# A change to a kernel

A Trainium2 kernel in raw Bass for eight cores. Each change is traced through the code before it is run; then its result is given, and at the end why.

## The inputs

From the reference program:

~~~python
D_MODEL = 1024
BATCH = 8
SEQ = 2048
DEPTH = 1
DEC_BATCH = 128
DEC_SEQ = 4
PAST_LEN = 16384
PAGE_SIZE = 128
N_META = 16
POOL_WINDOWS = (2, 4, 8, 16)
N_POOL_GROUPS = len(POOL_WINDOWS)
POOL_W = D_MODEL // 2
POOL_GC = POOL_W // N_POOL_GROUPS
POOL_BUF = max(POOL_WINDOWS) - 1
CONV_W = D_MODEL - POOL_W
CONV_HEADS = 4
CONV_K = 3
CONV_BUF = CONV_K - 1
MIX_W = POOL_W + CONV_W
IN_W = POOL_W + 3 * CONV_W
D_FF = 4 * D_MODEL
EPS = 1e-6
kernel_name = "hymba_pool_shortconv_decode_step"
def setup_inputs(seed: int = 0) -> dict:
    key = jax.random.key(seed)
    ks = jax.random.split(key, 16)
    f32 = jnp.float32
    n = lambda k, s, sc: jax.random.normal(k, s, f32) * sc
    return {
        "x_prompt": n(ks[0], (BATCH, SEQ, D_MODEL), 1.0),
        "x_sample": n(ks[1], (DEC_BATCH, DEC_SEQ, D_MODEL), 1.0),
        "state_pool": n(ks[2], (DEPTH, DEC_BATCH, POOL_BUF, POOL_W), 1.0),
        "state_conv": n(ks[3], (DEPTH, DEC_BATCH, CONV_BUF, CONV_W), 1.0),
        "meta_tokens": n(ks[4], (N_META, D_MODEL), 1.0),
        "norm1_g": 1.0 + n(ks[5], (DEPTH, D_MODEL), 0.05),
        "w_in": n(ks[6], (DEPTH, D_MODEL, IN_W), D_MODEL ** -0.5),
        "pool_w": n(ks[7], (DEPTH, N_POOL_GROUPS, POOL_GC, POOL_GC), POOL_GC ** -0.5),
        "pool_scale": 1.0 + n(ks[8], (DEPTH, POOL_W), 0.1),
        "conv_w": n(ks[9], (DEPTH, CONV_K, CONV_W), CONV_K ** -0.5),
        "w_out": n(ks[10], (DEPTH, MIX_W, D_MODEL), MIX_W ** -0.5),
        "norm2_g": 1.0 + n(ks[11], (DEPTH, D_MODEL), 0.05),
        "w1": n(ks[12], (DEPTH, D_MODEL, D_FF), D_MODEL ** -0.5),
        "w2": n(ks[13], (DEPTH, D_FF, D_MODEL), D_FF ** -0.5),
        "final_g": 1.0 + n(ks[14], (D_MODEL,), 0.05),
    }
~~~

## The kernel

This version passes the check below. Parts that the changes do not touch are left out, as marked.

~~~python
import contextlib
import numpy as np
import concourse.bass as bass
import concourse.mybir as mybir
from concourse.bass_utils import run_bass_kernel_spmd
F32 = mybir.dt.float32
BF16 = mybir.dt.bfloat16
U8 = mybir.dt.uint8
ALU = mybir.AluOpType
AF = mybir.ActivationFunctionType
N_CORES = 8
D = 1024
SEQ = 2048
NMETA = 16
NSEQ_S = 16
TS = 4
NS = NSEQ_S * TS
EPS = 1e-6
POOL_WIN = (2, 4, 8, 16)
PROMPT_COLS = (448, 464, 464, 448, 224)
NG = len(PROMPT_COLS)
LAST = NG - 1
SKIP = tuple(NMETA if g == 0 else 0 for g in range(NG))
CSKIP = tuple(NMETA - 2 if g == 0 else 0 for g in range(NG))
SCOLS = tuple(NS if g == LAST else 0 for g in range(NG))
M_OUT = tuple(PROMPT_COLS[g] + SCOLS[g] for g in range(NG))
N_IN = tuple(SKIP[g] + M_OUT[g] for g in range(NG))
NB = max(N_IN)
H = 16
UL = H + max(PROMPT_COLS)
# ... lines 31 to 36 stand in the diff
        self.passed = {}
    def wait_ge(self, sem, count):
        if count > self.passed.get(id(sem), 0):
            self.queue.wait_ge(sem, count)
            self.passed[id(sem)] = count
def build_nc():
    nc = bass.Bass("TRN2", target_bir_lowering=False)
    def din(name, shape):
        return nc.dram_tensor(name, list(shape), F32, kind="ExternalInput").ap()
    def dout(name, shape):
        return nc.dram_tensor(name, list(shape), F32, kind="ExternalOutput").ap()
    xg = [din("x%d" % g, [4, 128, 2, N_IN[g]] if g < 2 else [128, 8, N_IN[g]]) for g in range(NG)]
    cst_d = din("cst", [128, 40])
    sp_d = din("sp", [128, 4, 240])
    sc_d = din("sc", [128, 4, 32])
    win0_d = din("win0", [4, 128, 2, 4, 128])
    win_d = din("win", [3, 4, 128, 8, 128])
# ... lines 54 to 60 stand in the diff
    nps = dout("nps", [128, 4, 240])
    ncs = dout("ncs", [128, 4, 32])
    TOTAL = 212736
    big = nc.alloc_sbuf_tensor("big", [128, TOTAL], U8)
    cur = [0]
    def carve(nbytes, dt, pattern=None, at=None, **kw):
        if at is None:
            off = cur[0]
            cur[0] += (nbytes + 63) // 64 * 64
        else:
            off = at
        assert off + nbytes <= TOTAL, (off, nbytes)
        v = big[:, off:off + nbytes].bitcast(dt)
        if pattern:
            v = v.rearrange(pattern, **kw)
        return v
# ... lines 77 to 80 left out
    H2_OFF, H2 = [], []
# ... lines 82 to 96 left out
    WIN = [carve(8 * 512 * 2, BF16, "p (c k e) -> p c k e", c=4, k=8) for _ in range(4)]
    WOUT_OFF = cur[0]
    WOUT = carve(8 * 1024 * 2, BF16, "p (k e) -> p k e", k=8)
    R2 = cur[0]
    UB = carve(4 * UL * 4, F32, "p (c n) -> p c n", c=4)
    UBS_OFF = cur[0]
    UBS = carve(4 * 304 * 4, F32, "p (c n) -> p c n", c=4)
    ZB = carve(4 * UL * 4, F32, "p (c n) -> p c n", c=4)
    ZBS = carve(4 * 96 * 4, F32, "p (c n) -> p c n", c=4)
    PT = [carve(UL * 4, F32) for _ in range(2)]
    R2_END = cur[0]
    MD_OFF = cur[0]
    MD = [carve(8 * NB * 2, BF16, "p (k n) -> p k n", k=8) for _ in range(2)]
    CV_OFF = cur[0]
    carve(4 * M_OUT[LAST] * 4, F32)
# ... lines 112 to 117 stand in the diff
    LO = carve(NB * 2, BF16)
    RS = carve(NB * 4, F32)
    PWF = carve(512 * 4, F32, "p (g c) -> p g c", g=4, at=H2_OFF[4])
    PWS = carve(512 * 2, BF16, "p (g c) -> p g c", g=4, at=H2_OFF[4] + 2048)
    CT = carve(4 * NB * 4, F32, "p (c n) -> p c n", c=4, at=H2_OFF[2])
    STG = [carve(4096, F32, "p (k n) -> p k n", k=2, at=o) for o in [X_OFF[2] + 4096 * j for j in range(3)] + [X_OFF[3] + 8192]]
    U1 = carve(4 * UL * 4, F32, "p (c n) -> p c n", c=4, at=X_OFF[3])
# ... lines 125 to 135 stand in the diff
    psall = nc.alloc_psum_tensor("psall", [128, 4096], F32).ap()
    PSP = [psall[:, i * 1024:(i + 1) * 1024].rearrange("p (t n) -> p t n", t=2) for i in range(4)]
    def ubuf(g):
        return U1 if g == 1 else UB
    def cvbuf(g, p):
# ... lines 141 to 146 stand in the diff
        return [(kind, g, p) for p in range(2)]
    ROUND = (two("u", 0) + two("u", 1) + two("c", 0) + two("h", 0) + [("c", 1, 0), ("b", 0, 0), ("c", 1, 1), ("b", 0, 1)] + two("h", 1) + four("o", 0)
             + two("b", 1) + four("o", 1) + two("u", 2) + two("c", 2) + two("h", 2) + two("b", 2) + two("u", 3) + two("c", 3) + two("h", 3) + two("b", 3)
             + four("o", 2) + two("u", 4) + two("c", 4) + two("h", 4) + four("o", 3) + two("b", 4) + four("f", 0) + four("o", 4) + four("f", 1))
# ... lines 151 to 159 stand in the diff
        return N_IN[v] if v < 5 else M_OUT[v % 5]
    def norm_dst(v, k):
        g = v % 5
        return H2[g][:, k:k + 1, :] if v < 5 else H2[g][:, k:k + 1, SKIP[g]:] if v < 10 else xcols(g, k, k + 1)
# ... lines 164 to 169 left out
    def tail_pair(p):
        return PSP[(p + 1) % 2]
    def tail_squares(half, p):
        return (CV0 if p == 0 else SQ[p % 2])[:, :, half * TM:half * TM + TM]
    SQUARE_V = (0, 5, 70, 74, 76, 80)
    with contextlib.ExitStack() as st:
        def sem(name):
            return st.enter_context(nc.semaphore(name))
        cst_in, pwf_in, sp_in, sc_in = sem("cst_in"), sem("pwf_in"), sem("sp_in"), sem("sc_in")
        x_in = [[sem("x%d_%d_in" % (g, j)) for j in range(4)] if g < 2 else sem("x%d_in" % g) for g in range(NG)]
        win0_in = [sem("win0_%d_in" % j) for j in range(4)]
# ... lines 181 to 187 stand in the diff
        cast_v, cast_a = sem("cast_v"), sem("cast_a")
        u_full, c_full, h_full, b_full, o_full = sem("u_full"), sem("c_full"), sem("h_full"), sem("b_full"), sem("o_full")
        f_full, d_full, t_full, stat_full, fold_full = sem("f_full"), sem("d_full"), sem("t_full"), sem("stat_full"), sem("fold_full")
# ... lines 191 to 196 stand in the diff
        stap = [sem("stap%d" % c) for c in range(4)]
        z_halo = [sem("z_halo%d" % c) for c in range(4)]
        pws_set, wout_folded = sem("pws_set"), sem("wout_folded")
        sq_done, sum_chain, hi_done, ln_done, rs_done, applied = sem("sq_done"), sem("sum_chain"), sem("hi_done"), sem("ln_done"), sem("rs_done"), sem("applied")
        t_added, t_sq, t_sum, t_gain_a, t_gain_p, t_ln, t_rs, t_scaled = (sem("t_added"), sem("t_sq"), sem("t_sum"), sem("t_gain_a"), sem("t_gain_p"),
                                                                          sem("t_ln"), sem("t_rs"), sem("t_scaled"))
        block = st.enter_context(nc.Block())
        def emptied(kind, g, p):
            if kind == "u":
                return (u_out_v, 2 * g + p + 1) if g < 2 else (u_out_a, 2 * (g - 2) + p + 1) if g < LAST else (us_out, p + 1)
            if kind == "c":
                return (c_out_v, 2 * g + p + 1) if g < 2 else (c_out_a, 2 * (g - 2) + p + 1) if g < LAST else (cs_out, p + 1)
            if kind == "h":
# ... lines 210 to 219 stand in the diff
            e.wait_ge(win_in[1][0], 16)
            queue.dma_start(out=PWF, in_=pwt_d).then_inc(pwf_in, 16)
            e.wait_ge(wout_in[1], 16)
            e.wait_ge(cast_v, 4)
# ... lines 224 to 226 left out
            e.wait_ge(pool_done, 6)
# ... lines 228 to 233 left out
            e.wait_ge(y_done, 8)
# ... lines 235 to 238 left out
            queue.dma_start(out=npp, in_=UB[:, :, L - 15:L]).then_inc(npp_out, 16)
            e.wait_ge(us_out, 2)
            e.wait_ge(sp_in, 16)
            queue.dma_start(out=nps, in_=UBS[:, :, 64:304]).then_inc(nps_out, 16)
            e.wait_ge(z_done, 10)
            queue.dma_start(out=ncp, in_=ZB[:, :, L - 2:L]).then_inc(ncp_out, 16)
            queue.dma_start(out=ncs, in_=ZBS[:, :, 64:96]).then_inc(ncs_out, 16)
            def store(g, j):
                e.wait_ge(applied, 8 * (8 + g) + 2 * j + 2)
# ... lines 248 to 253 left out
            for j in range(2):
                e.wait_ge(t_scaled, j + 1)
                queue.dma_start(out=yg[LAST][0, j], in_=OUT[0][:, 4 * j:4 * j + 4, :]).then_inc(y_out, 16)
            e.wait_ge(t_scaled, 3)
            queue.dma_start(out=yg[LAST][1, 0], in_=OUT[1][:, 0:4, :]).then_inc(y_out, 16)
            e.wait_ge(y_out, 16 * 20)
            e.wait_ge(npp_out, 16)
            e.wait_ge(nps_out, 16)
            e.wait_ge(ncp_out, 16)
            e.wait_ge(ncs_out, 16)
        @block.tensor
# ... lines 265 to 274 stand in the diff
            def gained(g, k):
                if g == 0:
                    e.wait_ge(gained_v, k + 1)
                elif k in (1, 4, 6):
# ... lines 279 to 281 left out
            def first_stat(j):
                e.wait_ge(first_sum, j + 1)
                ins = queue.matmul(out=PSP[3][:, 0, 0:N_IN[0]], lhsT=ONES32, rhs=SQ4[j][:, 0, 0:N_IN[0]], start=(j == 0), stop=(j == 3))
                if j == 3:
                    ins.then_inc(stat_full, 1)
            def u_step(g, j):
# ... lines 288 to 290 left out
                for c in range(4):
                    ps = claim("u", g, c // 2) if j == 0 and c % 2 == 0 else PSP[pair("u", g, c // 2)]
                    for k in (2 * j, 2 * j + 1):
                        gained(g, k)
                        ins = queue.matmul(out=ps[:, c % 2, 0:N_IN[g]], lhsT=WIN0K[:, k, c, :], rhs=H2[g][:, k, :], start=(k == 0), stop=(k == 7))
                    if j == 3 and c % 2 == 1:
                        ins.then_inc(u_full, 1)
            def stat(v):
# ... lines 299 to 302 left out
                else:
                    e.wait_ge(applied, 8 * (v - 4) + 8)
                queue.matmul(out=PSP[3][:, v % 2, 0:n], lhsT=ONES, rhs=HI[:, 0:n], start=True, stop=False)
                queue.matmul(out=PSP[3][:, v % 2, 0:n], lhsT=ONES, rhs=LO[:, 0:n], start=False, stop=True).then_inc(stat_full, 1)
            def fold(q):
# ... lines 308 to 313 left out
                for t in range(2):
                    ins = queue.matmul(out=PSP[3][:, t, :], lhsT=PWS[:, q, :], rhs=WOUT[:, q, t * 512:(t + 1) * 512], start=True, stop=True)
                ins.then_inc(fold_full, 1)
            def in_proj(kind, g, p, full, fold_at=None, stat_at=None):
# ... lines 318 to 320 left out
                ps = claim(kind, g, p)
                for t in range(2):
# ... lines 323 to 325 left out
                    for k in range(8):
                        if stat_at is not None and stat_at[0:2] == (t, k):
                            stat(stat_at[2])
                        if g >= 2:
                            e.wait_ge(applied, 8 * (g - 2) + k + 1)
                        ins = queue.matmul(out=ps[:, t, 0:n], lhsT=WIN0K[:, k, c, :] if q == 0 else WIN[q][:, c, k, :], rhs=H2[g][:, k, skip:],
# ... lines 332 to 334 left out
                ins.then_inc(full, 1)
            def mixed_chunk(g, k):
                if k == 0:
                    e.wait_ge(pool0_done, g + 1)
                    if g == LAST:
                        e.wait_ge(spool, 1)
                elif k < 4:
                    e.wait_ge(pool_done, 3 * g + k)
                    if g == LAST:
                        e.wait_ge(spool, (5, 10, 16)[k - 1])
                else:
                    e.wait_ge(y_done, 2 * g + (k - 4) // 2 + 1)
# ... lines 347 to 351 left out
            def out_proj(g, p, stat_at=None):
                n, m = M_OUT[g], MD[g % 2]
                order = (4, 5, 6, 7, 0, 1, 2, 3) if g == 0 else (4, 5, 0, 1, 2, 3, 6, 7)
                ps = claim("o", g, p)
                parts = (order[:6], order[6:]) if p == 0 else (order,)
                for part in parts:
                    for t in range(2):
                        d = 2 * p + t
                        for k in part:
# ... lines 361 to 363 left out
                            ins = queue.matmul(out=ps[:, t, 0:n], lhsT=WOUT[:, k, d * 128:(d + 1) * 128], rhs=m[:, k, 0:n],
                                               start=(k == order[0]), stop=(k == order[7]))
                ins.then_inc(o_full, 1)
            def up(i, p, stat_at=None):
                b, g = divmod(i, NG)
                n, h = M_OUT[g], p // 2
                ps = claim("f", i, p)
                e.wait_ge(w1_in[b % 2][h], 16 * (b // 2 + 1))
                for t in range(2):
                    f = 2 * (p % 2) + t
                    for k in range(8):
                        if stat_at is not None and stat_at[0:2] == (t, k):
                            stat(stat_at[2])
                        if b == 0:
                            e.wait_ge(applied, 8 * (3 + g) + k + 1)
# ... lines 379 to 394 stand in the diff
                lo, h = half * TM, p // 2
                ps = claim("f", NSTEP - 1 + half, p)
                for t in range(2):
                    f = 2 * (p % 2) + t
                    for k in range(8):
                        ins = queue.matmul(out=ps[:, t, 0:TM], lhsT=W1H[1][h][:, k, f * 128:(f + 1) * 128], rhs=H2[LAST][:, k, lo:lo + TM],
                                           start=(k == 0), stop=(k == 7))
                ins.then_inc(f_full, 1)
# ... lines 403 to 418 stand in the diff
                out = PSP[2][:, half, 0:TM]
                e.wait_ge(t_sum, (3, 4)[half])
                parts = (0, 2, 3) if half else (0,)
                for p in parts:
                    if p:
                        e.wait_ge(t_sq, 4 * half + p + 1)
                    for t in range(2):
                        ins = queue.matmul(out=out, lhsT=ONES32, rhs=tail_squares(half, p)[:, t, :], start=(p + t == 0), stop=(p == parts[-1] and t == 1))
                ins.then_inc(stat_full, 1)
# ... lines 428 to 439 left out
            queue.matmul(out=PSP[3][:, 1, 0:N_IN[1]], lhsT=ONES32, rhs=SQ4[3][:, 0, 0:N_IN[1]], start=False, stop=True).then_inc(stat_full, 1)
# ... lines 441 to 493 left out
            up(1, 1)
            up(1, 2, stat_at=(0, 1, 9))
            up(1, 3)
# ... lines 497 to 502 stand in the diff
                down(NSTEP - 3, p)
            for p in range(3):
                down(NSTEP - 2, p)
            stat(12)
            down(NSTEP - 2, 3)
# ... lines 508 to 518 left out
        def add_squares(e, queue, v, j):
# ... lines 520 to 524 left out
            queue.tensor_tensor(out=ACC[:, :, 0:n], in0=ACC[:, :, 0:n], in1=SQ[j % 2][:, :, 0:n], op=ALU.add).then_inc(sum_chain, 1)
        def fold_sum(e, queue, v):
            n = norm_n(v)
            e.wait_ge(sum_chain, chain(v) + 3)
            queue.tensor_tensor(out=ACC[:, 0, 0:n], in0=ACC[:, 0, 0:n], in1=ACC[:, 1, 0:n], op=ALU.add).then_inc(sum_chain, 1)
        def low_part(e, queue, v):
            n = norm_n(v)
            e.wait_ge(hi_done, v - 1)
            e.wait_ge(stat_full, v)
            queue.tensor_tensor(out=LO[:, 0:n], in0=ACC[:, 0, 0:n], in1=HI[:, 0:n], op=ALU.subtract).then_inc(sum_chain, 1)
        def conv_rms(e, queue, g, c):
# ... lines 536 to 539 left out
            queue.tensor_tensor(out=cv, in0=cv, in1=RSD[g][0][:, SKIP[g]:SKIP[g] + n], op=ALU.mult).then_inc(tap[c], 1)
        def pool0(e, queue, g):
            u, L = ubuf(g), H + PROMPT_COLS[g]
            u_there(e, g, 0)
            if g >= 2:
                e.wait_ge(o_full, 4 * (g - 2) + 4)
            queue.tensor_tensor(out=MD[g % 2][:, 0, 0:PROMPT_COLS[g]], in0=u[:, 0, H - 1:L - 1], in1=u[:, 0, H:L], op=ALU.subtract).then_inc(pool0_done, 1)
# ... lines 547 to 551 left out
        def spool_add(e, queue, c, level):
            L, Hh, step = 304, 240, 16 << level
            lo = Hh - (POOL_WIN[c] - 2) * 16 + 16 * sum(2 << i for i in range(level))
            src = UBS[:, c, :] if level == 0 else PT[(level - 1) % 2]
# ... lines 556 to 564 left out
        def free_a2(e, i, p):
            if i == 0:
                e.wait_ge(ncp_out, 16)
                e.wait_ge(ncs_out, 16)
                e.wait_ge(spool, 16)
                e.wait_ge(pool_done, 15)
                for c in range(4):
                    e.wait_ge(tap[c], 17)
                    e.wait_ge(stap[c], 3)
            elif i == 1:
                e.wait_ge(o_full, 20)
            else:
                e.wait_ge(d_full, 4 * (min(i, NSTEP - 1) - 2) + 4)
        @block.vector
        def _(queue):
# ... lines 580 to 598 left out
            def scaled_out(g, p, dst, lo, hi, off, power, done):
                kind = "u" if done is u_out_v else "c"
# ... lines 601 to 617 left out
            def z_out(g, p):
                c0, lo, n = 2 * p, (0 if g == 0 else H) + CSKIP[g], PROMPT_COLS[g] + SKIP[g] - CSKIP[g]
                ps = PSP[pair("h", g, p)]
# ... lines 621 to 627 left out
                ins = queue.tensor_tensor(out=z, in0=ps[:, :, 0:n], in1=y, op=ALU.mult)
                if SCOLS[g]:
                    zs = ZBS[:, c0:c0 + 2, 32:96]
                    e.wait_ge(cs_out, p + 1)
                    ins = queue.tensor_tensor(out=zs, in0=ps[:, :, n:n + NS], in1=zs, op=ALU.mult)
# ... lines 633 to 659 left out
            def pool(g, c):
                w, L, i = POOL_WIN[c], H + PROMPT_COLS[g], 3 * g + c - 1
                e.wait_ge(scan_done, i + 1)
                if g >= 2:
                    e.wait_ge(o_full, 4 * (g - 2) + 4)
                queue.scalar_tensor_tensor(out=MD[g % 2][:, c, 0:L - H], in0=ubuf(g)[:, c, H:L], scalar=-float(w), in1=PT[i % 2][:, H:L],
                                           op0=ALU.mult, op1=ALU.add).then_inc(pool_done, 1)
            def spool0():
                e.wait_ge(us_out, 1)
                e.wait_ge(sp_in, 16)
                e.wait_ge(o_full, 12)
                queue.tensor_tensor(out=MD[0][:, 0, PROMPT_COLS[LAST]:M_OUT[LAST]], in0=UBS[:, 0, 224:288], in1=UBS[:, 0, 240:304], op=ALU.subtract).then_inc(spool, 1)
            def spool_end(c):
                levels = c + 1
                e.wait_ge(spool, SPOOL[c] + levels + 1)
                queue.tensor_tensor(out=MD[0][:, c, PROMPT_COLS[LAST]:M_OUT[LAST]], in0=PT[(levels - 1) % 2][:, 240:304], in1=PT[levels % 2][:, 240:304],
                                    op=ALU.add).then_inc(spool, 1)
            def conv_tap(g, c, j):
# ... lines 678 to 680 left out
                queue.scalar_tensor_tensor(out=cv, in0=ZB[:, c, H - 2 + j:H - 2 + j + n], scalar=cw[:, j, c:c + 1], in1=cv, op0=ALU.mult, op1=ALU.add).then_inc(tap[c], 1)
            def conv_stap(c, j):
# ... lines 683 to 685 left out
                queue.scalar_tensor_tensor(out=cv, in0=ZBS[:, c, 16 * j:16 * j + NS], scalar=cw[:, j, c:c + 1], in1=cv, op0=ALU.mult, op1=ALU.add).then_inc(stap[c], 1)
            def y_out_pair(g, p):
# ... lines 688 to 693 left out
                if g >= 2:
                    e.wait_ge(o_full, 4 * (g - 2) + 4)
                queue.tensor_tensor(out=MD[g % 2][:, 4 + c0:6 + c0, 0:n], in0=PSP[pair("b", g, p)][:, :, 0:n], in1=cvbuf(g, p)[:, :, 0:n], op=ALU.mult).then_inc(y_done, 1)
            def add_mixed(g, p):
                x = xcols(g, 2 * p, 2 * p + 2)
                e.wait_ge(o_full, 4 * g + p + 1)
                queue.tensor_tensor(out=x, in0=PSP[pair("o", g, p)][:, :, 0:M_OUT[g]], in1=x, op=ALU.add).then_inc(x_mixed, 1)
            def add_mlp(i, p):
                g = i % NG
                x = xcols(g, 2 * p, 2 * p + 2)
                e.wait_ge(d_full, 4 * i + p + 1)
                queue.tensor_tensor(out=x, in0=PSP[pair("d", i, p)][:, :, 0:M_OUT[g]], in1=x, op=ALU.add).then_inc(x_added, 1)
            def apply(v, k):
# ... lines 707 to 710 left out
                elif v == 4:
                    e.wait_ge(fold_full, 4)
                elif 5 <= v < 10:
                    e.wait_ge(b_full, 2 * g + 2)
                if v >= 10:
# ... lines 716 to 723 stand in the diff
            def tail_add(half, p):
                i = 4 * half + p
                x = X[LAST][:, 2 * p:2 * p + 2, half * TM:half * TM + TM]
                e.wait_ge(t_full, i + 1)
                queue.tensor_tensor(out=x, in0=tail_pair(p)[:, :, 0:TM], in1=x, op=ALU.add).then_inc(t_added, 1)
            def tail_scale(half, j):
# ... lines 730 to 734 left out
                queue.tensor_tensor(out=y, in0=y, in1=PSP[2][:, half, 0:TM].unsqueeze(1).to_broadcast([128, 4, TM]), op=ALU.mult).then_inc(t_scaled, 1)
# ... lines 736 to 966 left out
            fold_sum(e, queue, 9)
            low_part(e, queue, 9)
            square(1, 1, 1, 0, M_OUT[1])
# ... lines 970 to 977 stand in the diff
                    square(17, 2, 1, 0, M_OUT[2])
            for k in range(6):
                apply(10, k)
# ... lines 981 to 987 left out
            square(18, 2, 0, 0, M_OUT[3])
# ... lines 989 to 1028 left out
        def _(queue):
# ... lines 1030 to 1084 left out
            def keep_ws(g, c):
                L, i = H + PROMPT_COLS[g], 3 * g + c - 1
                e.wait_ge(scan_done, i + 1)
                queue.copy(out=WS[:, c:c + 1], in_=PT[i % 2][:, L - 1:L]).then_inc(ws_kept, 1)
            def tap0(g, c):
                p, n = c // 2, PROMPT_COLS[g]
                e.wait_ge(z_done, 2 * g + p + 1)
                if g == 0:
                    e.wait_ge(stat_full, 2)
                else:
                    e.wait_ge(z_halo[c], g)
                    e.wait_ge(y_done, 7 if g == LAST else 2 * (g - 1) + p + 1)
# ... lines 1097 to 1102 left out
            def z_halo_copy(g, c):
                L = H + PROMPT_COLS[g]
                e.wait_ge(tap[c], taps(g) + 3)
                queue.copy(out=ZB[:, c, H - 2:H], in_=ZB[:, c, L - 2:L]).then_inc(z_halo[c], 1)
            def u_out(g, p):
                c0, n = 2 * p, PROMPT_COLS[g]
                ps = PSP[pair("u", g, p)]
                e.wait_ge(u_full, 2 * g + p + 1)
                r = 0 if g == 2 else g - 1
                e.wait_ge(pool_done, 3 * r + 2 * p + 1)
# ... lines 1113 to 1115 left out
                queue.copy(out=UB[:, c0:c0 + 2, H:H + n], in_=ps[:, :, 0:n]).then_inc(u_out_a, 1)
                if SCOLS[g]:
                    e.wait_ge(y_done, 8)
                    queue.copy(out=UBS[:, c0:c0 + 2, 240:304], in_=ps[:, :, n:n + NS]).then_inc(us_out, 1)
            def c_out(g, p):
                c0, n = 2 * p, PROMPT_COLS[g]
                ps = PSP[pair("c", g, p)]
# ... lines 1123 to 1125 left out
                queue.copy(out=ZB[:, c0:c0 + 2, H:H + n], in_=ps[:, :, 0:n]).then_inc(c_out_a, 1)
                if SCOLS[g]:
                    queue.copy(out=ZBS[:, c0:c0 + 2, 32:96], in_=ps[:, :, n:n + NS]).then_inc(cs_out, 1)
# ... lines 1129 to 1132 left out
            def fold_out(q):
                e.wait_ge(fold_full, q + 1)
                queue.copy(out=WOUT[:, q, :].rearrange("p (t n) -> p t n", t=2), in_=PSP[3]).then_inc(wout_folded, 1)
            def spool_less(c):
                levels = c + 1
# ... lines 1138 to 1157 stand in the diff
                if half == 0 and p == 0:
                    e.wait_ge(y_done, 10)
                if half == 0 and p in (1, 2):
                    e.wait_ge(sum_chain, chain(13) + 3)
                if p == 3:
                    e.wait_ge(t_sum, (1, 4)[half])
                queue.activation(out=tail_squares(half, p), in_=X[LAST][:, 2 * p:2 * p + 2, half * TM:half * TM + TM], func=AF.Square).then_inc(t_sq, 1)
            def tail_gain(half, k):
                e.wait_ge(t_added, 4 * half + k // 2 + 1)
                queue.activation(out=OUT[half][:, k:k + 1, :], in_=X[LAST][:, k:k + 1, half * TM:half * TM + TM], func=AF.Copy, scale=fgT[:, k:k + 1]).then_inc(t_gain_a, 1)
            def tail_log(half):
                e.wait_ge(stat_full, 15 + half)
                e.wait_ge(*(t_rs, 1) if half else (rs_done, 16))
                queue.activation(out=RS[:, 0:TM], in_=PSP[2][:, half, 0:TM], func=AF.Ln, bias=EPS).then_inc(t_ln, 1)
            def tail_rms(half):
                e.wait_ge(t_ln, half + 1)
                queue.activation(out=PSP[2][:, half, 0:TM], in_=RS[:, 0:TM], func=AF.Exp, scale=-0.5).then_inc(t_rs, 1)
# ... lines 1175 to 1335 left out
            relu_square(1, 0)
            relu(1, 1, M_OUT[1])
            log_rms(9)
            rms(9)
# ... lines 1340 to 1345 stand in the diff
                sq(10, j)
            relu_square(17, 0)
            high(10)
            relu_square(17, 1)
            log_rms(10)
            relu(17, 2, M_OUT[2])
# ... lines 1352 to 1404 left out
            queue.dma_start(out=yg[LAST][1, 1], in_=OUT[1][:, 4:8, :]).then_inc(y_out, 16)
        @block.gpsimd
        def _(queue):
# ... lines 1408 to 1419 left out
            def load_w1(b, h):
                if b == 0:
                    e.wait_ge(*((u_full, 10), (c_full, 10))[h])
# ... lines 1423 to 1444 stand in the diff
                total = tail_squares(half, 0)
                queue.tensor_tensor(out=total, in0=total, in1=tail_squares(half, p), op=ALU.add).then_inc(t_sum, 1)
            def tail_gain(k):
                e.wait_ge(t_added, 4 + k // 2 + 1)
                queue.tensor_scalar(out=OUT[1][:, k:k + 1, :], in0=X[LAST][:, k:k + 1, TM:2 * TM], scalar1=fgT[:, k:k + 1], scalar2=None, op0=ALU.mult).then_inc(t_gain_p, 1)
# ... lines 1450 to 1466 left out
            low_part(e, queue, 7)
            add_squares(e, queue, 8, 1)
            spool_add(e, queue, 3, 0)
# ... lines 1470 to 1485 stand in the diff
                    add_squares(e, queue, v, j)
            fold_sum(e, queue, 13)
            for p in range(1, 4):
# ... lines 1489 to 1493 left out
def kernel(x_prompt, x_sample, state_pool, state_conv, meta_tokens, norm1_g, w_in, pool_w, pool_scale, conv_w,
           w_out, norm2_g, w1, w2, final_g):
# ... lines 1496 to 1498 left out
    def feat(a):
        k = a.shape[-1] // 128
        return np.ascontiguousarray(a.reshape(-1, k, 128).transpose(2, 1, 0))
    cst = np.concatenate([f(norm1_g).reshape(8, 128).T, f(norm2_g).reshape(8, 128).T, f(final_g).reshape(8, 128).T,
                          f(pool_scale).reshape(4, 128).T, f(conv_w).reshape(12, 128).T], axis=1)
    wq = f(w_in).reshape(8, 128, 4, 4, 128)
    win = wq.transpose(2, 3, 1, 0, 4)[[2, 3, 1]]
    shared = {
# ... lines 1507 to 1513 stand in the diff
        m = dict(shared)
        sl = slice(c * NSEQ_S, (c + 1) * NSEQ_S)
        xs = x_sample[sl].transpose(1, 0, 2).reshape(NS, D)
        cols = np.concatenate([meta, x_prompt[c], xs], axis=0)
        at = 0
        for g in range(NG):
            x = feat(cols[at:at + N_IN[g]])
            m["x%d" % g] = f(x.reshape(128, 4, 2, N_IN[g]).transpose(1, 0, 2, 3)) if g < 2 else x
            at += N_IN[g]
        m["sp"] = f(feat(state_pool[0, sl].transpose(1, 0, 2).reshape(240, 512)))
        m["sc"] = f(feat(state_conv[0, sl].transpose(1, 0, 2).reshape(32, 512)))
# ... lines 1525 to 1547 left out
~~~

## The check

Each version is built for the chip and then run in the instruction-level simulator with its race detector on. The run must end, and the outputs must be finite and agree with the reference within bounds. A version can fail by a data race, a semaphore race, a deadlock, NaN or inf, wrong values, a read of memory that it has not written, or a refusal by the build. The simulator fills memory that was never written with NaN and refuses most reads of bytes that still belong to an earlier tile.

## Change 1, to the kernel above

~~~diff
--- before.py
+++ after.py
@@ -31,6 +31,8 @@
 NBLK = 4
 NSTEP = NBLK * NG
 TM = M_OUT[LAST] // 2
+SEVEN = (5, 6, 7, 8, 10, 11, 12, 13, 15, 16)
+FIXED = (3, 15)
 class Engine:
     def __init__(self, queue):
         self.queue = queue
@@ -54,7 +56,7 @@
     pwt_d = din("pwt", [128, 4, 128])
     wout_d = din("wout", [2, 128, 4, 1024])
     w1_d = din("w1", [8, 128, 8, 512])
-    w2_d = din("w2", [4, 2, 128, 4, 1024])
+    w2_d = din("w2", [4, 4, 128, 8, 256])
     yg = [dout("y%d" % g, [4, 128, 2, M_OUT[g]] if g < LAST else [2, 2, 128, 4, TM]) for g in range(NG)]
     npp = dout("npp", [128, 4, 15])
     ncp = dout("ncp", [128, 4, 2])
@@ -112,6 +114,7 @@
     CV0 = carve(2 * NB * 4, F32, "p (t n) -> p t n", t=2, at=CV_OFF)
     CV1 = carve(2 * NB * 4, F32, "p (t n) -> p t n", t=2, at=UBS_OFF)
     CVL = carve(4 * M_OUT[LAST] * 4, F32, "p (t n) -> p t n", t=4, at=CV_OFF)
+    SQ_OFF = cur[0]
     SQ = [carve(2 * NB * 4, F32, "p (t n) -> p t n", t=2) for _ in range(2)]
     ACC = carve(2 * NB * 4, F32, "p (t n) -> p t n", t=2)
     HI = carve(NB * 2, BF16)
@@ -125,11 +128,15 @@
     assert 4 * NB * 4 <= 8 * N_IN[2] * 2 and 4 * UL * 4 <= 8192 <= 8 * N_IN[3] * 4 - 4096
     RSD = [[carve(NB * 4, F32, at=X_OFF[4] + (2 * g + j) * NB * 4) for j in range(2)] for g in range(2)]
     W1H = [[carve(8 * 512 * 2, BF16, "p (k f) -> p k f", k=8, at=R0 + (2 * i + h) * 8192) for h in range(2)] for i in range(2)]
-    W2B = [carve(8 * 1024 * 2, BF16, "p (c d) -> p c d", c=8, at=o) for o in (R2, WOUT_OFF)]
+    W2B = carve(8 * 1024 * 2, BF16, "p (o c d) -> p o c d", o=4, c=8, at=WOUT_OFF)
+    WSUM = [carve(4 * 512 * 2, BF16, "p (k f) -> p k f", k=4, at=o) for o in (R2, R2 + 4096, R2 + 8192, R2 + 12288, CV_OFF)]
+    XSUM = [carve(2 * NB * 2, BF16, "p (k n) -> p k n", k=4, at=SQ_OFF + j * 2 * NB * 2) for j in range(5)]
+    assert 5 * 2 * NB * 2 <= 3 * 2 * NB * 4
     A2_OFF = [R2 + 16384, MD_OFF]
     assert A2_OFF[0] + 8 * NB * 2 <= R2_END and A2_OFF[0] >= R2 + 4 * UL * 4 + 4 * 304 * 4
     A2 = [carve(8 * NB * 2, BF16, "p (c n) -> p c n", c=8, at=o) for o in A2_OFF]
     RB = [carve(2 * NB * 4, F32, "p (t n) -> p t n", t=2, at=MD_OFF + 8 * NB * 2 + i * 2 * NB * 4) for i in range(2)]
+    RT = [carve(NB * 4, F32, at=MD_OFF + 8 * NB * 2 + i * NB * 4) for i in range(4)]
     OUT = [carve(8 * TM * 4, F32, "p (k n) -> p k n", k=8, at=H2_OFF[i]) for i in range(2)]
     WIN0K = WIN[0].rearrange("p c k e -> p (c k e)").rearrange("p (k c e) -> p k c e", k=8, c=4)
     SQ4 = (SQ[0], SQ[1], ACC, CV0)
@@ -141,6 +148,9 @@
         return CVL[:, 2 * p:2 * p + 2, :] if g == LAST else (CV0, CV1)[p]
     def xcols(g, k0, k1):
         return X[g][:, k0:k1, SKIP[g]:]
+    def xhalves(g):
+        h = M_OUT[g] // 2
+        return [[H2[g][:, 4 * k:4 * k + 4, SKIP[g] + c * h:SKIP[g] + (c + 1) * h] for c in range(2)] for k in range(2)]
     def four(kind, i):
         return [(kind, i, p) for p in range(4)]
     def two(kind, g):
@@ -151,9 +161,28 @@
     for i in range(NSTEP - 2):
         ROUND += four("d", i) + (four("f", i + 2) if i + 2 < NSTEP - 1 else [])
     ROUND += four("d", NSTEP - 2) + four("f", NSTEP - 1) + four("f", NSTEP)
-    PLACE = {unit: i for i, unit in enumerate(ROUND)}
+    PLACE, BEFORE, held, turn = {}, {}, {}, 0
+    for kind, g, p in ROUND:
+        fixed = kind in "df" and FIXED[0] <= (g if kind == "d" else g - 2 + 0.5) <= FIXED[1]
+        if kind == "f" and g in SEVEN:
+            if p % 2:
+                continue
+            unit, places = ("s", g, p // 2), (p, p + 1)
+        else:
+            unit, places = (kind, g, p), (p if fixed else turn % 3,)
+            turn = 0 if fixed else turn + 1
+        PLACE[unit] = places[0]
+        BEFORE[unit] = [held[q] for q in places if q in held]
+        for q in places:
+            held[q] = unit
     def pair(kind, g, p):
-        return PLACE[kind, g, p] % 3
+        return PLACE[kind, g, p]
+    def seven(i):
+        return sum(j < i for j in SEVEN)
+    def relus(i):
+        return 4 * i + 4 * seven(i)
+    def firsts(i):
+        return 4 * (i - seven(i))
     def norm_src(v, k0, k1):
         return X[v][:, k0:k1, :] if v < 5 else xcols(v % 5, k0, k1)
     def norm_n(v):
@@ -181,7 +210,7 @@
         win_in = [None] + [[sem("win%d_%d_in" % (q, c)) for c in range(4)] for q in range(1, 4)]
         wout_in = [sem("wout%d_in" % j) for j in range(2)]
         w1_in = [[sem("w1_%d_%d_in" % (i, h)) for h in range(2)] for i in range(2)]
-        w2_in = [[sem("w2_%d_%d_in" % (i, h)) for h in range(2)] for i in range(2)]
+        w2_in = [sem("w2_%d_in" % p) for p in range(4)]
         npp_out, nps_out, ncp_out, ncs_out, y_out = sem("npp_out"), sem("nps_out"), sem("ncp_out"), sem("ncs_out"), sem("y_out")
         ones_set, ones32_set, zero_set, psc_set = sem("ones_set"), sem("ones32_set"), sem("zero_set"), sem("psc_set")
         gained_v, gained_a, first_sq, first_sum = sem("gained_v"), sem("gained_a"), sem("first_sq"), sem("first_sum")
@@ -191,6 +220,7 @@
         u_out_v, u_out_a, us_out, c_out_v, c_out_a, cs_out = sem("u_out_v"), sem("u_out_a"), sem("us_out"), sem("c_out_v"), sem("c_out_a"), sem("cs_out")
         z_done, y_done, x_mixed, relu_done, x_added = sem("z_done"), sem("y_done"), sem("x_mixed"), sem("relu_done"), sem("x_added")
         squared_v, squared_a = sem("squared_v"), sem("squared_a")
+        w_summed, xs_summed, m_full, m_out, combined = sem("w_summed"), sem("xs_summed"), sem("m_full"), sem("m_out"), sem("combined")
         u_halo, scan0_done, scan_done, ws_kept, pool0_done, pool_done, spool = (sem("u_halo"), sem("scan0_done"), sem("scan_done"), sem("ws_kept"),
                                                                                  sem("pool0_done"), sem("pool_done"), sem("spool"))
         tap = [sem("tap%d" % c) for c in range(4)]
@@ -210,10 +240,14 @@
                 return z_done, 2 * g + p + 1
             if kind == "b":
                 return y_done, 2 * g + p + 1
-            return {"o": x_mixed, "f": relu_done, "d": x_added}[kind], 4 * g + p + 1
+            if kind == "f":
+                return relu_done, relus(g) + p + 1
+            return {"o": x_mixed, "d": x_added}[kind], 4 * g + p + 1
         def hidden(i):
             on_v = sum(v <= i for v in SQUARE_V)
-            return (squared_v, on_v) if i in SQUARE_V else (squared_a, i + 1 - on_v)
+            if i // 4 in SEVEN:
+                return squared_a, relus(i // 4 + 1) - on_v
+            return (squared_v, on_v) if i in SQUARE_V else (squared_a, relus(i // 4) + i % 4 + 1 - on_v)
         @block.sync
         def _(queue):
             e = Engine(queue)
@@ -265,10 +299,16 @@
         def _(queue):
             e = Engine(queue)
             def claim(kind, g, p):
-                i = PLACE[kind, g, p]
-                if i >= 3:
-                    e.wait_ge(*emptied(*ROUND[i - 3]))
-                return PSP[i % 3]
+                for before in BEFORE[kind, g, p]:
+                    if before[0] == "s":
+                        n = 2 * seven(before[1]) + before[2]
+                        e.wait_ge(combined, 6 * n + 6)
+                        e.wait_ge(relu_done, relus(before[1]) + 4 * before[2] + 2)
+                    else:
+                        e.wait_ge(*emptied(*before))
+                if PLACE[kind, g, p] == 3:
+                    e.wait_ge(applied, 64)
+                return PSP[PLACE[kind, g, p]]
             def warm(n):
                 for _ in range(n):
                     queue.matmul(out=PSP[2][:, 1, 0:128], lhsT=ONES, rhs=ONES, start=True, stop=True)
@@ -379,16 +419,42 @@
                         ins = queue.matmul(out=ps[:, t, 0:n], lhsT=W1H[b % 2][h][:, k, f * 128:(f + 1) * 128], rhs=H2[g][:, k, SKIP[g]:],
                                            start=(k == 0), stop=(k == 7))
                 ins.then_inc(f_full, 1)
+            def seven_up(i, u):
+                b, g = divmod(i, NG)
+                h, w = M_OUT[g] // 2, W1H[b % 2]
+                x = xhalves(g)
+                claim("s", i, u)
+                n = 2 * seven(i) + u
+                A, B = (PSP[2 * u][:, t, :] for t in range(2))
+                C, DD = (PSP[2 * u + 1][:, t, :] for t in range(2))
+                e.wait_ge(w_summed, 5 * b)
+                e.wait_ge(xs_summed, 5 * seven(i) + 5)
+                def product(out, wq, xq, start, stop):
+                    for t in range(2):
+                        f = 2 * u + t
+                        for k in range(4):
+                            ins = queue.matmul(out=out[:, t * h:(t + 1) * h], lhsT=wq[:, k, f * 128:(f + 1) * 128], rhs=xq[:, k, 0:h],
+                                               start=(start and t + k == 0), stop=(stop and t == 1 and k == 3), skip_group_check=True)
+                    ins.then_inc(m_full, 1)
+                product(A, w[0][:, 0:4, :], XSUM[1], True, False)
+                product(B, w[1][:, 4:8, :], XSUM[2], True, False)
+                product(C, WSUM[0], XSUM[0], True, False)
+                product(DD, WSUM[3], XSUM[3], True, True)
+                e.wait_ge(m_out, n + 1)
+                product(A, WSUM[2], x[1][1], False, True)
+                e.wait_ge(combined, 6 * n + 1)
+                product(B, WSUM[1], x[0][0], False, True)
+                e.wait_ge(combined, 6 * n + 2)
+                product(C, WSUM[4], XSUM[4], False, True)
             def down(i, p):
                 b, g = divmod(i, NG)
                 n = M_OUT[g]
                 ps = claim("d", i, p)
+                e.wait_ge(w2_in[p], 16 * (b + 1))
                 for t in range(2):
-                    d = 2 * p + t
                     for f in range(8):
-                        e.wait_ge(w2_in[b % 2][f // 4], 16 * (b // 2 + 1))
                         e.wait_ge(*hidden(4 * i + f // 2))
-                        ins = queue.matmul(out=ps[:, t, 0:n], lhsT=W2B[b % 2][:, f, d * 128:(d + 1) * 128], rhs=A2[i % 2][:, f, 0:n],
+                        ins = queue.matmul(out=ps[:, t, 0:n], lhsT=W2B[:, p, f, t * 128:(t + 1) * 128], rhs=A2[i % 2][:, f, 0:n],
                                            start=(f == 0), stop=(f == 7))
                 ins.then_inc(d_full, 1)
             def tail_up(half, p):
@@ -403,16 +469,15 @@
             def tail_down(half, p, part=None):
                 i = 4 * half + p
                 if i < 2:
-                    e.wait_ge(relu_done, 4 * NSTEP + (2, 4)[i])
+                    e.wait_ge(relu_done, relus(NSTEP) + (2, 4)[i])
                 else:
                     e.wait_ge(t_added, i - 1)
                 for t in range(2):
-                    d = 2 * p + t
                     for f in range(8):
                         e.wait_ge(*hidden(4 * (NSTEP - 1 + half) + f // 2))
                         if part is not None and (t, f) == part:
                             tail_stat(0)
-                        ins = queue.matmul(out=tail_pair(p)[:, t, 0:TM], lhsT=W2B[1][:, f, d * 128:(d + 1) * 128], rhs=A2[1][:, f, half * TM:half * TM + TM],
+                        ins = queue.matmul(out=tail_pair(p)[:, t, 0:TM], lhsT=W2B[:, p, f, t * 128:(t + 1) * 128], rhs=A2[1][:, f, half * TM:half * TM + TM],
                                            start=(f == 0), stop=(f == 7))
                 ins.then_inc(t_full, 1)
             def tail_stat(half):
@@ -497,6 +562,10 @@
             for i in range(NSTEP - 3):
                 for p in range(4):
                     down(i, p)
+                if i + 2 in SEVEN:
+                    for u in range(2):
+                        seven_up(i + 2, u)
+                    continue
                 for p in range(4):
                     up(i + 2, p, stat_at=(1, 5, 10) if (i, p) == (15, 2) else (0, 0, 11) if (i, p) == (16, 3) else None)
             for p in range(4):
@@ -716,8 +785,54 @@
                     e.wait_ge(sq_done, 4 * (v - 2) + 4)
                 queue.scalar_tensor_tensor(out=norm_dst(v, k), in0=norm_src(v, k, k + 1), scalar=norm_gain(v)[:, k:k + 1],
                                            in1=PSP[3][:, v % 2, 0:n].unsqueeze(1), op0=ALU.mult, op1=ALU.mult).then_inc(applied, 1)
+            def sum_w(b):
+                w = W1H[b % 2]
+                a11, a12, a21, a22 = w[0][:, 0:4, :], w[0][:, 4:8, :], w[1][:, 0:4, :], w[1][:, 4:8, :]
+                for h in range(2):
+                    e.wait_ge(w1_in[b % 2][h], 16 * (b // 2 + 1))
+                e.wait_ge(spool, 16)
+                e.wait_ge(pool_done, 15)
+                e.wait_ge(y_done, 10)
+                for done in (npp_out, nps_out, ncp_out, ncs_out):
+                    e.wait_ge(done, 16)
+                e.wait_ge(m_full, 14 * seven(5 * b))
+                for j, (p, q, op) in enumerate(((a11, a22, ALU.add), (a21, a22, ALU.add), (a11, a12, ALU.add), (a21, a11, ALU.subtract), (a12, a22, ALU.subtract))):
+                    queue.tensor_tensor(out=WSUM[j], in0=p, in1=q, op=op).then_inc(w_summed, 1)
+            def sum_x(i):
+                g = i % NG
+                h = M_OUT[g] // 2
+                (b11, b12), (b21, b22) = xhalves(g)
+                e.wait_ge(applied, 8 * (3 + g) + 8)
+                e.wait_ge(stat_full, 10)
+                e.wait_ge(m_full, 14 * seven(i))
+                for j, (p, q, op) in enumerate(((b11, b22, ALU.add), (b12, b22, ALU.subtract), (b21, b11, ALU.subtract), (b11, b12, ALU.add), (b21, b22, ALU.add))):
+                    queue.tensor_tensor(out=XSUM[j][:, :, 0:h], in0=p, in1=q, op=op).then_inc(xs_summed, 1)
+            def combine(i, u):
+                n, m = 2 * seven(i) + u, M_OUT[i % NG]
+                A, B = (PSP[2 * u][:, t, 0:m] for t in range(2))
+                C, DD = (PSP[2 * u + 1][:, t, 0:m] for t in range(2))
+                q, t22 = RT[2 + u][:, 0:m], RT[1][:, 0:m]
+                e.wait_ge(m_out, n + 1)
+                e.wait_ge(m_full, 7 * n + 2)
+                queue.tensor_tensor(out=q, in0=B, in1=q, op=ALU.add).then_inc(combined, 1)
+                e.wait_ge(m_full, 7 * n + 3)
+                e.wait_ge(combined, 6 * n + 1)
+                before = relus(i) + 3 if u else relus(i)
+                e.wait_ge(squared_a, before - sum(v < 4 * i for v in SQUARE_V))
+                queue.tensor_tensor(out=t22, in0=C, in1=q, op=ALU.add).then_inc(combined, 1)
+                e.wait_ge(m_full, 7 * n + 4)
+                e.wait_ge(combined, 6 * n + 2)
+                queue.tensor_tensor(out=t22, in0=DD, in1=t22, op=ALU.add).then_inc(combined, 1)
+                e.wait_ge(m_full, 7 * n + 6)
+                e.wait_ge(combined, 6 * n + 3)
+                e.wait_ge(relu_done, relus(i) + 4 * u + 2)
+                queue.tensor_tensor(out=t22, in0=t22, in1=B, op=ALU.subtract).then_inc(combined, 1)
+                e.wait_ge(m_full, 7 * n + 7)
+                queue.tensor_tensor(out=q, in0=C, in1=q, op=ALU.add).then_inc(combined, 1)
+                e.wait_ge(combined, 6 * n + 5)
+                queue.tensor_tensor(out=q, in0=q, in1=A, op=ALU.subtract).then_inc(combined, 1)
             def square(i, p, m, lo, n):
-                e.wait_ge(relu_done, 4 * i + p + 1)
+                e.wait_ge(relu_done, relus(i) + p + 1)
                 free_a2(e, i, p)
                 r = RB[p % 2][:, :, 0:n]
                 queue.tensor_tensor(out=A2[m][:, 2 * p:2 * p + 2, lo:lo + n], in0=r, in1=r, op=ALU.mult).then_inc(squared_v, 1)
@@ -970,8 +1085,15 @@
             for k in range(8):
                 apply(9, k)
             for i in range(NSTEP - 4):
+                if i + 2 in SEVEN:
+                    sum_x(i + 2)
                 for p in range(4):
                     add_mlp(i, p)
+                if i + 3 in (5, 10, 15):
+                    sum_w((i + 3) // 5)
+                if i + 2 in SEVEN:
+                    for u in range(2):
+                        combine(i + 2, u)
                 if i == 15:
                     fold_sum(e, queue, 10)
                     low_part(e, queue, 10)
@@ -1138,20 +1260,52 @@
                 e.wait_ge(spool, SPOOL[c] + levels)
                 queue.activation(out=PT[levels % 2][:, 240:304], in_=UBS[:, c, 240:304], func=AF.Copy, scale=-float(POOL_WIN[c])).then_inc(spool, 1)
             def relu(i, p, n):
-                e.wait_ge(f_full, 4 * i + p + 1)
+                e.wait_ge(f_full, firsts(i) + p + 1)
                 if i == 0:
                     e.wait_ge(o_full, 16)
                 if 4 * i + p >= 2:
                     e.wait_ge(*hidden(4 * i + p - 2))
                 queue.activation(out=RB[p % 2][:, :, 0:n], in_=PSP[pair("f", i, p)][:, :, 0:n], func=AF.Relu).then_inc(relu_done, 1)
             def square(i, p, m, lo, n):
-                e.wait_ge(relu_done, 4 * i + p + 1)
+                e.wait_ge(relu_done, relus(i) + p + 1)
                 free_a2(e, i, p)
                 queue.activation(out=A2[m][:, 2 * p:2 * p + 2, lo:lo + n], in_=RB[p % 2][:, :, 0:n], func=AF.Square).then_inc(squared_a, 1)
             def relu_square(i, p):
                 n = M_OUT[i % NG]
                 relu(i, p, n)
                 square(i, p, i % 2, 0, n)
+            def take_third(i, u):
+                n, m = 2 * seven(i) + u, M_OUT[i % NG]
+                e.wait_ge(m_full, 7 * n + 1)
+                e.wait_ge(squared_a, relus(i) - sum(v < 4 * i for v in SQUARE_V))
+                queue.copy(out=RT[2 + u][:, 0:m], in_=PSP[2 * u][:, 0, 0:m]).then_inc(m_out, 1)
+            def seven_square(i, u, r):
+                m = M_OUT[i % NG]
+                h = m // 2
+                n = 2 * seven(i) + u
+                done = relus(i) + 4 * u + r
+                off = sum(v < 4 * i for v in SQUARE_V)
+                if r < 2:
+                    e.wait_ge(m_full, 7 * n + 5 + r)
+                    e.wait_ge(squared_a, done - off)
+                    src, y = PSP[2 * u][:, r, 0:m], RT[0][:, 0:m]
+                else:
+                    e.wait_ge(combined, 6 * n + (4, 6)[r - 2])
+                    src = y = RT[1 if r == 2 else 2 + u][:, 0:m]
+                f, c = ((0, 1), (1, 0), (1, 1), (0, 0))[r]
+                queue.activation(out=y, in_=src, func=AF.Relu).then_inc(relu_done, 1)
+                e.wait_ge(relu_done, done + 1)
+                free_a2(e, i, 0)
+                out = A2[i % 2][:, 4 * f + 2 * u:4 * f + 2 * u + 2, c * h:(c + 1) * h]
+                queue.activation(out=out, in_=y.rearrange("p (c n) -> p c n", c=2), func=AF.Square).then_inc(squared_a, 1)
+            def seven_hidden(i):
+                take_third(i, 0)
+                for r in range(3):
+                    seven_square(i, 0, r)
+                take_third(i, 1)
+                seven_square(i, 0, 3)
+                for r in range(4):
+                    seven_square(i, 1, r)
             def tail_square(half, p):
                 i = 4 * half + p
                 e.wait_ge(t_added, i + 1)
@@ -1340,6 +1494,9 @@
             relu_square(1, 2)
             relu_square(1, 3)
             for i in range(2, NSTEP - 3):
+                if i in SEVEN:
+                    seven_hidden(i)
+                    continue
                 for p in range(4):
                     relu_square(i, p)
             for j in range(4):
@@ -1423,22 +1580,15 @@
                 elif b == 1:
                     e.wait_ge(*((h_full, 10), (b_full, 10))[h])
                 else:
-                    e.wait_ge(f_full, 4 * (NG * (b - 2) + LAST) + 2 * h + 2)
+                    e.wait_ge(f_full, firsts(NG * (b - 2) + LAST) + 2 * h + 2)
                 queue.dma_start(out=W1H[b % 2][h], in_=w1_d[2 * b + h]).then_inc(w1_in[b % 2][h], 16)
             def load_w2(b):
-                if b == 0:
-                    e.wait_ge(spool, 16)
-                    e.wait_ge(pool_done, 15)
-                    e.wait_ge(y_done, 10)
-                    e.wait_ge(npp_out, 16)
-                    e.wait_ge(nps_out, 16)
-                    e.wait_ge(ncp_out, 16)
-                elif b == 1:
-                    e.wait_ge(o_full, 20)
-                else:
-                    e.wait_ge(d_full, 4 * (NG * (b - 2) + LAST) + 4)
-                for h in range(2):
-                    queue.dma_start(out=W2B[b % 2][:, 4 * h:4 * h + 4, :], in_=w2_d[b, h]).then_inc(w2_in[b % 2][h], 16)
+                for p in range(4):
+                    if b == 0:
+                        e.wait_ge(o_full, 20)
+                    else:
+                        e.wait_ge(d_full, 4 * (NG * (b - 1) + LAST) + p + 1)
+                    queue.dma_start(out=W2B[:, p], in_=w2_d[b, p]).then_inc(w2_in[p], 16)
             def tail_sum(half, p):
                 e.wait_ge(t_sq, 4 * half + p + 1)
                 e.wait_ge(t_sum, 3 * half + p - 1)
@@ -1470,16 +1620,16 @@
             add_squares(e, queue, 8, 2)
             spool_add(e, queue, 3, 1)
             add_squares(e, queue, 8, 3)
-            load_w2(0)
             load_w1(1, 0)
             load_w1(1, 1)
             add_squares(e, queue, 9, 1)
-            load_w2(1)
+            load_w2(0)
             load_w1(2, 0)
             load_w1(2, 1)
-            load_w2(2)
+            load_w2(1)
             load_w1(3, 0)
             load_w1(3, 1)
+            load_w2(2)
             load_w2(3)
             for v in (10, 11, 12):
                 for j in range(1, 4):
@@ -1507,7 +1657,7 @@
         "cst": f(cst), "win0": f(wq[:, :, 0].reshape(4, 2, 128, 4, 128).transpose(0, 2, 1, 3, 4)), "win": f(win), "pwt": f(f(pool_w).reshape(4, 128, 128).transpose(2, 0, 1)),
         "wout": f(f(w_out).reshape(2, 4, 128, 1024).transpose(0, 2, 1, 3)),
         "w1": f(f(w1).reshape(8, 128, 8, 512).transpose(2, 1, 0, 3)),
-        "w2": f(f(w2).reshape(4, 2, 4, 128, 1024).transpose(0, 1, 3, 2, 4)),
+        "w2": f(f(w2).reshape(4, 8, 128, 4, 256).transpose(0, 3, 2, 1, 4)),
     }
     in_maps = []
     for c in range(N_CORES):
~~~

### Trace

1. The hunks, in order:
   - Constants: `SEVEN`, `FIXED`.
   - `w2_d` becomes [4,4,128,8,256]; the host array is re-laid to match.
   - Memory: `SQ_OFF`; one `W2B` on `WOUT_OFF`; `WSUM` on `R2` and `CV_OFF`; `XSUM` over `SQ`/`ACC`; `RT` over `RB`; `xhalves`.
   - PSUM: `PLACE`, `BEFORE`, and PSP[3] as a fourth pair. Counts: `seven`, `relus`, `firsts`.
   - Semaphores: `w2_in` per quarter; `w_summed`, `xs_summed`, `m_full`, `m_out`, `combined`; `emptied` and `hidden` recounted.
   - TensorE: `claim`, `seven_up`, `down`, `tail_down`, main loop.
   - VectorE: `sum_w`, `sum_x`, `combine`, loop.
   - ScalarE: `take_third`, `seven_square`, `seven_hidden`.
   - GpSimd: `load_w1` and `load_w2` waits and order.

2. Sizes. NB = 464, UL = 480. `W2B` is 16384 bytes, exactly `WOUT`. `WSUM[0..3]` fill R2 to R2+16384, where `A2[0]` begins; `WSUM[4]` takes 4096 of the 4608 bytes at `CV_OFF`. One `XSUM` is 1856 bytes, 928 bf16, 4 × 232; the largest h is 464/2 = 232. Five end at 9280 of 11136. `RT` is 4 × 1856 = 7424, from MD_OFF+7424 to CV_OFF. No allocation grows.

3. Is the algebra right? With a = W1 blocks (f half, k half) and b = x blocks (k half, column half): A = a11(b12−b22) = M3, then += (a11+a12)b22 = M5. B = a22(b21−b11) = M4, then += (a21+a22)b11 = M2. C = M1, then += (a12−a22)(b21+b22) = M7. DD = (a21−a11)(b11+b12) = M6.
   `take_third` puts M3 in q. `combine`: q = M4+M3; t22 = M1+M3+M4; += M6; −B(M4+M2) gives M1−M2+M3+M6 = C22. q += C(M1+M7); −A(M3+M5) gives M1+M4−M5+M7 = C11. A is C12 and B is C21. The table `((0, 1), (1, 0), (1, 1), (0, 0))` files them so. Each lands in `A2` chunks 4f+2u and 4f+2u+1, columns c·h onward, matching `f = 2 * u + t`.

4. PSUM accumulation. Each product fills one bank: t=0 at columns 0..h, t=1 at h..2h, with `start and t + k == 0`. The Trainium skill's PSUM page says `first_mm` clears the bits of the whole bank, so t=1, k=0 overwrites and later matmuls add. The second products use start False over set bits and add. At most 464 columns fit a bank. A, B and C are read mid-group; that page allows a synchronised read of a partial sum. `skip_group_check=True` is passed; what the builder does with it is not shown.

5. Bank order, i=5, n=0, u=0. `m_full` 1..4 are A, B, C, DD. The second A waits `m_out` ≥ 1, so the copy is over. The second B waits `combined` 1, the second C `combined` 2: each partial reader has finished. ScalarE reads A at `m_full` 5 and B at 6; VectorE rereads B and later A only after `relu_done` ≥ relus(5)+2, so two readers never share a bank. Every VectorE instruction has one PSUM input at most. Same-engine read-after-write is covered by `combined` waits 1, 2, 3 and 5.

6. `RT` reuse. RT[0] is rewritten after `squared_a` ≥ done−off. RT[1] for u=1 waits relus(i)+3 squares, the third being RT[1]'s own. RT[2+u] waits all squares of earlier steps. Returning to `RB` at i=9: `relu(9,0)` waits `hidden(34)`; 34//4 = 8 is in `SEVEN`, so all eight squares are required. This closes.

7. Counts. seven(10)=4, seven(15)=8, relus(20)=80+40=120. `SQUARE_V` before index 20 gives off=2, so i=5 wants 20−2=18 from ScalarE. firsts(9)=20: f0..f4 made 20 increments of `f_full`, so up(9) makes 21..24. `load_w1(3,h)` waits 22 or 24. `load_w1(2,h)` waits firsts(4)+2h+2 = 18 or 20. Both agree.

8. PSUM places. Before d3 the turn equals the old modulus. d3..d15 and f5..f16 use place p, seven units (0,1) and (2,3). PSP[3] also holds statistics: does d(3,3) overwrite statistic 9? `applied` starts counting at v=2 (`8 * (3 + g)` for v=5+g), so 64 is v=9's last reader, and `claim` waits it. At the other end, statistic 10 in up(17,2) needs sums of x group 0 after block step 15, hence after add_mlp(15,3) read PSP[3]. From f17 the turn restarts: f17 takes 0,1,2,0, then d16, f18, d17, d18, f19, and f20 takes 0,1,2,0. `tail_pair(0)`=PSP[1] waits relus(20)+2 and PSP[0] relus(20)+4, matching f(20,1) and f(20,3). `d(i-1)` after a seven unit waits `combined` 6n+6 and both PSUM relus.

9. Can `sum_w(1)` overwrite live `UB`, `UBS`, `ZB` or `CVL`? It waits `spool`, `pool_done`, `y_done` and all four output DMAs. `pool0_done` is not named; yet VectorE is behind add_mlp(2), hence behind `d_full`, and TensorE passed `mixed_chunk(4,0)` with `pool0_done` ≥ 5 before any down. The reuse is ordered. `sum_w(2)` waits m_full 56 and `sum_w(3)` 112: all seven-products of the previous block.

10. `XSUM` over `SQ`/`ACC`. `sum_x(5)` waits `stat_full` 10, after v=9's squares were summed and split. Each later one waits m_full 14·seven(i). `sq(10,0)` follows `seven_hidden(16)` on ScalarE, whose last relu waits `combined` 6n+6, reached after m_full 7n+7. So TensorE has finished reading `XSUM`.

11. `W2B` single buffer. `load_w2(b)` quarter p waits d_full 4(5(b−1)+4)+p+1, the last reader of that quarter; block 0 waits `o_full` 20 for `WOUT`. `down` waits w2_in[p] ≥ 16(b+1). One DMA per semaphore is outstanding, so no partial counts mix. Host `transpose(0, 3, 2, 1, 4)` gives b, quarter, row, chunk, 256. A casting DMA stays on GpSimd.

12. Deadlock? GpSimd order is w2(0), w1(2) after f4, w2(1) after d4, w1(3) after f9, w2(2) after d9, w2(3) after d14. TensorE runs …f4, d3, f5, d4, f6, d5…; d5 needs w2(1), f10 needs sum_w(2) at VectorE i=7, f15 needs sum_w(3) at i=12. Each supplier lies earlier. Inside a unit: take_third(0), M5, relu 0, relu 1, combine step 4, relu 2, take_third(1), relu 3. `combine(i,1)` waits the third square of u=0, which needs only `combined` step 4 of u=0. No cycle.

13. Numbers. Operand sums are rounded to bf16 and results cancel; error in the ten affected up-projections grows perhaps two to three times. Bounds are not printed, so this remains a modest risk.

14. Weighing: no certain fault was found. The riskiest new access is the second accumulation into A, B and C beside partial readers, closed by `e.wait_ge(m_out, n + 1)`, `e.wait_ge(combined, 6 * n + 1)` and `e.wait_ge(combined, 6 * n + 2)`. The residual doubts are precision and the check's view of open groups. A pass is forecast.

Verdict before the run: it passes the check (chance of passing: 82 in 100).

### Result

The version passed the check. It also gave the right result on a Trainium2 chip.

## Why change 1 passed

A near version failed with a data race:

~~~text
PsumBankConflict: PSUM bank conflict (core 0): Activation READ(psall) and the earlier DVE READ(psall) both use PSUM bank 1, partitions 0-31, and nothing orders them: the earlier instruction is DVE instruction #301 and engine Activation is only synchronized with DVE instructions through #298.
Prior Instruction I-5537 : DVE TensorTensor out=[dt.float32@big_set+46832:[[53184, 128], [1, 448]]] in=[dt.float32@big_set+46832:[[53184, 128], [1, 448]], dt.float32@psall_set+512:[[4096, 128], [1, 448]]] op=AluOpType.subtract  update:S[combined]++1
[cut]
~~~

From that version to this one:

~~~diff
--- before.py
+++ after.py
@@ -826,4 +826,5 @@
                 e.wait_ge(m_full, 7 * n + 6)
                 e.wait_ge(combined, 6 * n + 3)
+                e.wait_ge(relu_done, relus(i) + 4 * u + 2)
                 queue.tensor_tensor(out=t22, in0=t22, in1=B, op=ALU.subtract).then_inc(combined, 1)
                 e.wait_ge(m_full, 7 * n + 7)
~~~

The easiest place to break is PSUM bank 1, which holds product B for u=0. ScalarE reads it in `seven_square` with r=1 (`PSP[2 * u][:, r, 0:m]`), and VectorE reads it in `combine` with `queue.tensor_tensor(out=t22, in0=t22, in1=B, op=ALU.subtract)`. Both become ready at the same count: `m_full` 7n+6 is what r=1 waits for (`7 * n + 5 + r`) and what the subtract waits for. Without a further wait nothing orders the two reads.

The near version lacks exactly one line, `e.wait_ge(relu_done, relus(i) + 4 * u + 2)`. Its message names a DVE subtract of width 448 from `psall_set+512`, updating `combined`, against an Activation read of bank 1. The rule comes from the message, and the PSUM page agrees: two engines on one bank and quadrant collide, reads against reads included.

With the line, the subtract starts only after the r=1 Relu has incremented `relu_done` to relus(i)+4u+2, so the read of B is over. The r=0 Relu is over too, which orders the later VectorE read of A in `queue.tensor_tensor(out=q, in0=q, in1=A, op=ALU.subtract)`. The wait makes no cycle, because r=0 and r=1 need only `m_full`, earlier squares and `free_a2`.

The trace in hindsight. Step 5 decided it: it named the rereads of B and A and the wait on `relu_done` at relus(i)+2, the value for u=0.

Step 8 is right that "f20 takes 0,1,2,0". From f17 the turn gives f17 0,1,2,0; d16 1,2,0,1; f18 2,0,1,2; d17 0,1,2,0; d18 1,2,0,1; f19 2,0,1,2; f20 0,1,2,0. Recounted, that value stands.

Step 12's "w1(2) after f4" matches the wait of 18 or 20. 

The run settles two open doubts: precision stayed within the bounds, and the check accepted `skip_group_check=True` with partial sums read mid-group. The correct chip result supports the precision and the partial sums read mid-group. Steps 9 and 10 lean partly on left-out lines, such as `mixed_chunk`'s caller order and `sq`.

To carry over. When a change lets ScalarE and VectorE both read one PSUM bank after the same matmul count, check that one reader waits for the other's completion, since two reads conflict as well.
